# A change to a kernel

A Trainium2 kernel in Tile. Each change is traced through the code before it is run; then its result is given, and at the end why.

## The inputs

From the reference program:

~~~python
D_MODEL = 1024
BATCH = 1
SEQ = 512
DEPTH = 2
N_A_LAYERS = DEPTH // 2
N_B_LAYERS = DEPTH - N_A_LAYERS
CONV_WIDTH = 3
D_FF = 2816
N_HEADS = 8
QK_NOPE_DIM = 128
QK_ROPE_DIM = 64
V_HEAD_DIM = 128
Q_LORA_RANK = 512
KV_LORA_RANK = 256
ROPE_THETA = 10000.0
RMS_EPS = 1e-6
Q_BLOCK = 128
kernel_name = "yoco_shortconv_mla_convffn_trunk"
_drawn_inputs = setup_inputs
def setup_inputs(seed: int = 0) -> dict:
    key = jax.random.key(seed)
    ks = jax.random.split(key, 24)
    f32 = jnp.float32
    def w(k, shape, fan_in):
        return jax.random.normal(k, shape, f32) * (fan_in ** -0.5)
    def gain(k, shape):
        return 1.0 + 0.02 * jax.random.normal(k, shape, f32)
    return {
        "x": jax.random.normal(ks[0], (BATCH, SEQ, D_MODEL), f32),
        "a_mix_norm": gain(ks[1], (N_A_LAYERS, D_MODEL)),
        "a_w_in": w(ks[2], (N_A_LAYERS, D_MODEL, 3 * D_MODEL), D_MODEL),
        "a_conv": w(ks[3], (N_A_LAYERS, CONV_WIDTH, D_MODEL), CONV_WIDTH),
        "a_w_out": w(ks[4], (N_A_LAYERS, D_MODEL, D_MODEL), D_MODEL),
        "b_mix_norm": gain(ks[5], (N_B_LAYERS, D_MODEL)),
        "b_w_dq": w(ks[6], (N_B_LAYERS, D_MODEL, Q_LORA_RANK), D_MODEL),
        "b_q_norm": gain(ks[7], (N_B_LAYERS, Q_LORA_RANK)),
        "b_w_uq": w(ks[8], (N_B_LAYERS, Q_LORA_RANK, N_HEADS * (QK_NOPE_DIM + QK_ROPE_DIM)), Q_LORA_RANK),
        "b_w_o": w(ks[9], (N_B_LAYERS, N_HEADS * V_HEAD_DIM, D_MODEL), N_HEADS * V_HEAD_DIM),
        "kv_in_norm": gain(ks[10], (D_MODEL,)),
        "w_dkv": w(ks[11], (D_MODEL, KV_LORA_RANK + QK_ROPE_DIM), D_MODEL),
        "kv_norm": gain(ks[12], (KV_LORA_RANK,)),
        "w_ukv": w(ks[13], (KV_LORA_RANK, N_HEADS * (QK_NOPE_DIM + V_HEAD_DIM)), KV_LORA_RANK),
        "ffn_norm": gain(ks[14], (DEPTH, D_MODEL)),
        "ffn_w_up": w(ks[15], (DEPTH, D_MODEL, 2 * D_FF), D_MODEL),
        "ffn_conv": w(ks[16], (DEPTH, CONV_WIDTH, 2 * D_FF), CONV_WIDTH),
        "ffn_w_down": w(ks[17], (DEPTH, D_FF, D_MODEL), D_FF),
        "final_norm": gain(ks[18], (D_MODEL,)),
    }
def setup_inputs(seed=0):
    import zlib
    import numpy as np
    out = dict(_drawn_inputs(seed))
    spreads = {}
    factors = {'b_mix_norm': 8.0,
     'b_q_norm': 8.0,
     'kv_in_norm': 8.0,
     'kv_norm': 8.0,
     'ffn_norm': 3.442,
     'final_norm': 2.9}
    for name, (base, spread) in spreads.items():
        noise = np.random.default_rng([zlib.crc32(name.encode()), seed]).standard_normal(out[name].shape)
        drawn = base * np.exp(spread * noise) if base else spread * noise
        out[name] = __import__('jax').numpy.asarray(drawn.astype(out[name].dtype))
    for name, factor in factors.items():
        out[name] = (out[name] * factor).astype(out[name].dtype)
    return out
~~~

## The kernel

This version passes the check below. Parts that the changes do not touch are left out, as marked.

~~~python
from contextlib import ExitStack
import numpy as np
import concourse.bass as bass
import concourse.tile as tile
from concourse import mybir
from concourse.masks import make_identity
from concourse._compat import with_exitstack
F32 = mybir.dt.float32
F32R = mybir.dt.float32r
AF = mybir.ActivationFunctionType
ALU = mybir.AluOpType
AX = mybir.AxisListType
P = 128
T = 512
D = 1024
# ... lines 16 to 24 stand in the diff
CB = 8
NEG = -3.0e38
G_MIX, G_FFN, G_KV, G_B, G_Q, G_C = 0, 8, 24, 32, 40, 44
C_A = 46
C_F = C_A + 24
NV = C_F + 2 * 3 * 2 * NFF
ORDER = [("v", 0), ("v", 1), ("r", 0), ("p", 0), ("r", 1), ("p", 1)]
for _h in range(NH):
    ORDER += [("s", _h)] + ([("a", _h - 1)] if _h else [])
    if _h < 6:
        ORDER += [("p", _h + 2)]
    elif _h == 6:
        ORDER += [("w", 1, 4, 8)]
    else:
        ORDER += [("w", 2, 4, 6)]
    ORDER += [("t", _h)]
# ... lines 41 to 89 stand in the diff
    ident = cp.tile([P, P], F32, name="ident")
    make_identity(nc, ident)
    ones_f = cp.tile([P, P], F32, name="ones_f")
    nc.gpsimd.memset(ones_f, 1.0)
    ones = cp.tile([P, P], F32R, name="ones")
    V.tensor_copy(ones, ones_f)
    S.activation(ones_f, ones_f, AF.Copy)
    def col(c):
        return pv[:, c:c + 1]
    def mm3(ps, w, a, start, stop):
        (wh, wl), (ah, al) = w, a
# ... lines 101 to 108 stand in the diff
                mid()
            mm3(ps, W.take(), a, i == 0, i == n - 1)
        return ps
    def pair(pool, tag, bufs):
        return (pool.tile([P, T], F32R, tag=tag + "H", name=nm(tag + "H"), bufs=bufs),
                pool.tile([P, T], F32R, tag=tag + "L", name=nm(tag + "L"), bufs=bufs))
    def split(pool, tag, bufs, src, gain=None):
        hi, lo = pair(pool, tag, bufs)
        if gain is None:
            S.activation(hi, src, AF.Copy)
            V.tensor_tensor(lo, src, hi, op=ALU.subtract)
        else:
            S.activation(hi, src, AF.Copy, scale=gain)
            V.scalar_tensor_tensor(lo, src, gain, hi, op0=ALU.mult, op1=ALU.subtract)
        return hi, lo
    class Norm:
        def __init__(self):
            self.acc = ap_.tile([P, T], F32, tag="acc", name=nm("acc"), bufs=1)
            self.n = 0
        def add(self, src):
            if self.n == 0:
                S.activation(self.acc, src, AF.Square)
            else:
                sq = ap_.tile([P, T], F32, tag="sq", name=nm("sq"), bufs=2)
# ... lines 133 to 143 stand in the diff
            d = ap_.tile([P, T], F32, tag="sq", name=nm("nd"), bufs=2)
            for b in range(4):
                bs = slice(b * P, b * P + P)
                V.tensor_tensor_reduce(out=d[:, bs], in0=ps[:, bs], in1=ident, scale=1.0, scalar=0.0,
                                       op0=ALU.mult, op1=ALU.add, accum_out=c[:, b:b + 1])
            v, t, r, e = (c[:, 4 * i:4 * i + 4] for i in range(4))
            V.tensor_scalar(v, v, 1.0 / (self.n * P), EPS, op0=ALU.mult, op1=ALU.add)
            S.activation(t, v, AF.Sqrt)
            V.reciprocal(r, t)
            V.tensor_tensor(t, v, r, op=ALU.mult)
            V.tensor_tensor(t, t, r, op=ALU.mult)
            V.tensor_scalar(t, t, -0.5, 1.5, op0=ALU.mult, op1=ALU.add)
            V.tensor_tensor(r, r, t, op=ALU.mult)
            rh = ap_.tile([P, 4], F32R, tag="nh", name=nm("nh"), bufs=2)
            S.activation(rh, r, AF.Copy)
            V.tensor_tensor(e, r, rh, op=ALU.subtract)
            self.d, self.r = [], ap_.tile([P, T], F32, tag="rstd", name=nm("rstd"), bufs=2)
            for x in (rh.bitcast(F32), e):
                d = ap_.tile([P, T], F32R, tag="sq", name=nm("nd"), bufs=2)
# ... lines 163 to 170 stand in the diff
    def conv(pool, tag, src, c, step, bufs=2):
        o = pool.tile([P, T], F32, tag=tag, name=nm(tag), bufs=bufs)
        S.activation(o, src, AF.Copy, scale=col(c + 2 * step))
        V.scalar_tensor_tensor(o[:, 1:], src[:, :T - 1], col(c + step), o[:, 1:], op0=ALU.mult, op1=ALU.add)
        V.scalar_tensor_tensor(o[:, 2:], src[:, :T - 2], col(c), o[:, 2:], op0=ALU.mult, op1=ALU.add)
        return o
    def scaled(pool, tag, ps, r, bufs=2):
# ... lines 178 to 209 stand in the diff
            nc.sync.dma_start(t, xT[len(h)])
# ... lines 211 to 285 stand in the diff
        nc.sync.dma_start(mask, tabs[2])
        nc.sync.dma_start(ct, tabs[0:2].rearrange("n p t -> p n t"))
        nc.sync.dma_start(sg, sign)
        cos, sin = (ct[:, i, :] for i in range(2))
        pd = [bank() for _ in range(3)]
        hb = []
# ... lines 292 to 298 stand in the diff
                norm.spread()
                rstd = norm.r
        hg = hb
        cn, norm = [], Norm()
# ... lines 303 to 306 left out
        ks = at.tile([P, T], F32, tag="tm", name="ks", bufs=5)
# ... lines 308 to 326 left out
        vs, kro = {}, []
        def values(half):
            wv = [W.take(4) for _ in range(2)]
            for tb in range(4):
                ps = bank()
                for k in range(2):
                    (wh, wl), (ch, cl) = wv[k], ckv[k]
                    ts_ = slice(tb * P, tb * P + P)
# ... lines 335 to 341 stand in the diff
                G.tensor_tensor(kr, kr, cos, op=ALU.mult)
                G.tensor_tensor(ks, ks, sin, op=ALU.mult)
                V.scalar_tensor_tensor(kr, ks, sg, kr, op0=ALU.mult, op1=ALU.add)
                kro.extend(split(at, "kr", 1, kr))
        qr = []
        def rope(half):
            pa, pb = gemm(ql), gemm(ql, None if half else normq.spread)
            a, b = (scaled(at, "tm", ps, normq.r, 5) for ps in (pa, pb))
            t, u = (at.tile([P, T], F32, tag="tm", name=nm("rp"), bufs=5) for _ in range(2))
            G.tensor_tensor(u, b, sin, op=ALU.mult)
            V.tensor_tensor(t, a, cos, op=ALU.mult)
            V.tensor_tensor(a, a, sin, op=ALU.mult)
# ... lines 354 to 360 stand in the diff
                    nc.sync.dma_start(q[32 * r:32 * r + 32, :].bitcast(F32), s[32 * i:32 * i + 32, :].bitcast(F32))
                qr.append(q)
        qk, es, pts, os_, sums = {}, {}, {}, {}, {}
        def project(hd):
            pk, pq = gemm(ckv), gemm(ql)
# ... lines 366 to 368 left out
        def scores(hd):
            kn, qn = qk.pop(hd)
# ... lines 371 to 388 left out
        def turn(hd):
            pts[hd] = pt = [at.tile([P, 1664], F32R, tag=f"pt{i}", name=nm("pt"), bufs=1) for i in range(2)]
            for i in range(4):
# ... lines 392 to 395 left out
                src = tp[:, :n].rearrange("p (j c) -> p j c", c=P)
# ... lines 397 to 399 left out
        def attend(hd):
            ps, pt = bank(), pts.pop(hd)
            for j in range(4):
                vh, vl = (x[:, (hd % 4) * P:(hd % 4) * P + P] for x in vs[j, hd // 4])
                ph, pl = (x[:, 512 * j:384 * j + 512] for x in pt)
                o = ps[:, j * P:]
# ... lines 406 to 427 stand in the diff
                for k in range(4):
                    PE.transpose(tp[tb][:, k * P:k * P + P], h[4 * half + k][:, tb * P:tb * P + P], ident)
            for tb in range(4):
                r[tb, half] = ap_.tile([P, T], F32, tag="h", name=nm("r"), bufs=KD)
# ... lines 432 to 567 stand in the diff
    parts = [c(i["a_mix_norm"][0]), c(i["ffn_norm"][0]), c(i["ffn_norm"][1]), c(i["kv_in_norm"]),
             c(i["b_mix_norm"][0]), c(i["b_q_norm"][0]), c(i["kv_norm"]), c(i["a_conv"][0]),
             c(i["ffn_conv"][0]), c(i["ffn_conv"][1])]
    return np.ascontiguousarray(np.concatenate(parts, axis=1))
def _tables():
# ... lines 573 to 578 left out
    return np.stack([np.tile(c, (4, 1)), np.tile(s, (4, 1)), mask]).astype(f)
def kernel(**inputs):
# ... lines 581 to 592 left out
    args = [nc.dram_tensor(k, a.shape, F32, kind="ExternalInput").ap() for k, a in arrays.items()]
    args.append(nc.dram_tensor("out", (T, D), F32, kind="ExternalOutput").ap())
# ... lines 595 to 598 left out
~~~

## The check

Each version is built for the chip and then run in the instruction-level simulator with its race detector on. The run must end, and the outputs must be finite and agree with the reference within bounds. A version can fail by a data race, a semaphore race, a deadlock, NaN or inf, wrong values, a read of memory that it has not written, or a refusal by the build. The simulator fills memory that was never written with NaN and refuses most reads of bytes that still belong to an earlier tile. Tile gives a tile its slot at its first write; tiles of one tag take their slots in the order in which the code first writes them, while other ready work may be reordered; a deadlock over slots is found when the kernel is built.

## Change 1, to the kernel above

~~~diff
--- before.py
+++ after.py
@@ -16,9 +16,12 @@
 KD = D // P
 DFF = 2816
 NFF = DFF // P
-SPLIT = 11
-AHEAD = 2
-POOL = range(106, 122, 2)
+FFN = [("p", 0), ("p", 1), ("p", 2), ("p", 3), ("Q", 4), ("Q", 6), ("D", 0, 0, 2), ("p", 8), ("Q", 9), ("Q", 11),
+       ("p", 13), ("Q", 14), ("D", 1, 0, 2), ("Q", 16), ("p", 18), ("Q", 19), ("D", 2, 0, 1), ("p", 21),
+       ("D", 2, 1, 2), ("D", 3, 0, 2)]
+PARTS = [(0, 6), (6, 14), (14, 18), (18, 22)]
+HID = 8
+POOL = {"W11", "W12", "S1", "W22", "S3"}
 NH = 8
 EPS = 1e-6
 SCALE = 192 ** -0.5
@@ -41,49 +44,195 @@
     ORDER += {3: [("w", 0, 0, 4)], 4: [("w", 0, 4, 8)], 5: [("w", 1, 0, 4)], 6: [("w", 2, 0, 4)],
               7: [("w", 2, 6, 8)]}.get(_h, [])
 ORDER += [("a", 7), ("w", 3, 0, 8)]
+def slots():
+    out, open_ = [], None
+    for what, *a in FFN:
+        if what == "Q":
+            out.append(("P1", a[0]))
+            if open_ is not None:
+                out += [("P4", open_), ("P3", open_), ("P6", a[0]), ("P2", a[0]), ("P5", a[0]), ("P7", a[0])]
+            else:
+                out += [("P2", a[0]), ("P6", a[0]), ("P5", a[0]), ("P7", a[0])]
+            open_ = a[0]
+        else:
+            out.append((what, *a))
+            if open_ is not None:
+                out += [("P4", open_), ("P3", open_)]
+                open_ = None
+    return out
+PROD = {"P1": ("W11", "B", True, 0), "P2": ("W12", "A", True, 2), "P6": ("S2", "B", False, 6),
+        "P5": ("S1", "C", True, 4), "P7": ("S3", "B", False, 5), "P4": ("W22", "B", False, 7),
+        "P3": ("S4", "C", False, 3)}
+class Plan:
+    def __init__(self):
+        self.kinds, self.loads, self.part, self.open, self.j = [], [], [], 0, None
+    def plain(self, blocks):
+        for b in blocks:
+            self.part.append(b)
+            if len(self.part) == CB:
+                self.kinds.append(("plain", []))
+                self.loads.append(self.part)
+                self.part = []
+    def cols(self, name, m, ks):
+        self.plain((name, k, m) for k in ks)
+    def prod(self, p, name, j):
+        assert not self.part
+        kind = PROD[p][0]
+        new = {"W11": ["11", "21"] + ["22"] * (not self.open), "W12": ["12"],
+               "W22": ["22"] * (self.open > 1)}.get(kind, [])
+        self.open += {"W11": 1, "S4": -1}.get(kind, 0)
+        self.kinds.append((kind, new))
+        j = {"W22": self.j}.get(kind, j)
+        self.j = j
+        for r in new:
+            row, half = int(r[0]) - 1, int(r[1]) - 1
+            self.loads.append([(name, 2 * i + half, row * NFF + j + s) for s in range(2) for i in range(KD // 2)])
+def plan():
+    p = Plan()
+    for k in range(KD):
+        for t in (1, 2, 0):
+            p.cols("win", t * KD, [k])
+    for m in range(1, KD):
+        for t in (1, 2, 0):
+            p.cols("win", t * KD + m, range(KD))
+    for m in range(KD):
+        p.cols("wout", m, range(KD))
+    def ffn(layer):
+        for what, j, *h in slots():
+            if what == "p":
+                p.cols(f"up{layer}", j, range(KD))
+                p.cols(f"up{layer}", NFF + j, range(KD))
+            elif what == "D":
+                for half in range(*h):
+                    if layer == 0:
+                        for m in range(4 * half, 4 * half + 4):
+                            p.cols("dn0", m, range(*PARTS[j]))
+                    else:
+                        for k in range(*PARTS[j]):
+                            p.plain(("dn1", k, 4 * half + c) for c in range(4))
+            else:
+                p.prod(what, f"up{layer}", j)
+    ffn(0)
+    for k in range(KD):
+        p.plain(("wd", k, m) for m in range(3))
+    for m in range(4):
+        p.cols("wq", m, range(KD))
+    for what, n, *ms in ORDER:
+        if what == "v":
+            for k in range(2):
+                p.plain(("wv", k, m) for m in range(4 * n, 4 * n + 4))
+        elif what == "r":
+            for m in range(2):
+                p.cols("rope", 2 * n + m, range(4))
+        elif what == "p":
+            p.cols("wk", n, range(2))
+            p.cols("qn", n, range(4))
+        elif what == "w":
+            for m in range(*ms):
+                p.cols("wo", m, (2 * n, 2 * n + 1))
+    ffn(1)
+    assert not p.part
+    return p
 class Weights:
     def __init__(self, nc, pool, src, prefetch):
         self.nc, self.pool, self.src = nc, pool, src
-        self.n = src.shape[0]
-        self.raw, self.ready, self.pos, self.prefetch = [], [], 0, prefetch
-    def load(self, a=0, z=CB):
+        self.kinds = plan().kinds
+        self.n = len(self.kinds)
+        self.raw, self.ready, self.done, self.pos, self.prefetch = 0, [], 0, 0, prefetch
+        self.first, self.groups, self.extra = [], [], None
+    def tile(self, tag, d, pool=None, bufs=3):
+        return (pool or self.pool).tile([P, CB * P], d, tag=tag, name=f"{tag}{self.raw}_{len(self.ready)}", bufs=bufs)
+    def load(self, t, a=0, z=CB):
+        s = slice(a * P, z * P)
+        self.nc.sync.dma_start(t[:, s], self.src[self.raw][:, s])
+        if z == CB:
+            self.raw += 1
+        return t
+    def raw_tile(self):
+        return self.tile("wraw", F32)
+    def spare(self, role):
+        return self.tile("x" + role, F32, self.extra, 1)
+    def split(self, raw, a=0, z=CB, engine=None):
         if a == 0:
-            c = len(self.raw)
-            self.raw.append([self.pool.tile([P, CB * P], d, tag=t, name=f"{t}{c}", bufs=3)
-                             for t, d in (("wraw", F32), ("whi", F32R), ("wlo", F32R))])
-        s = slice(a * P, z * P)
-        self.nc.sync.dma_start(self.raw[-1][0][:, s], self.src[len(self.raw) - 1][:, s])
-    def split(self, a=0, z=CB):
-        if a == 0:
-            self.ready.append(self.raw[len(self.ready)])
-        raw, hi, lo = (t[:, a * P:z * P] for t in self.ready[-1])
+            self.ready.append((self.tile("whi", F32R), self.tile("wlo", F32R)))
+        hi, lo = (t[:, a * P:z * P] for t in self.ready[-1])
+        raw = raw[:, a * P:z * P]
         self.nc.scalar.activation(hi, raw, AF.Copy)
-        e = self.nc.gpsimd if len(self.ready) in POOL else self.nc.vector
-        e.tensor_tensor(lo, raw, hi, op=ALU.subtract)
+        (engine or self.nc.vector).tensor_tensor(lo, raw, hi, op=ALU.subtract)
+    def prepare(self):
+        c = len(self.ready)
+        (kind, new), V, G = self.kinds[c], self.nc.vector, self.nc.gpsimd
+        e = G if kind in POOL or c in POOL else V
+        if kind == "W11":
+            self.groups.append({})
+        g = self.groups[0 if kind in ("W22", "S4") else -1] if self.groups else None
+        if kind != "W22":
+            for r in new:
+                g[r] = self.load(self.raw_tile() if r == "11" else self.spare(r))
+        if kind == "plain":
+            raw = self.first.pop(0) if self.first else self.load(self.raw_tile())
+        elif kind == "S2":
+            g["s3"], g["s2"] = self.spare("s3"), self.spare("s2")
+            V.tensor_tensor(g["s3"], g["11"], g["21"], op=ALU.add)
+            V.tensor_tensor(g["s2"], g["s3"], g["22"], op=ALU.add)
+            raw = g["s2"]
+        elif kind == "S1":
+            raw = g["21"]
+            self.sum(raw, g["22"])
+        elif kind == "S3":
+            raw = g["s3"]
+        elif kind == "S4":
+            raw = g["s2"]
+            self.sum(raw, g["12"])
+            self.groups.pop(0)
+        else:
+            raw = g[kind[1:]]
+        self.split(raw, engine=e)
+        if kind == "W22":
+            for r in new:
+                self.groups[-1][r] = self.load(self.spare(r))
+    def sum(self, a, b):
+        self.nc.vector.tensor_tensor(a, a, b, op=ALU.add)
+    def ahead(self):
+        while len(self.ready) < min(self.n, self.done + 1 + self.prefetch):
+            self.prepare()
     def take(self, n=1):
-        c, o = divmod(self.pos, CB)
-        assert o + n <= CB
-        while len(self.ready) < min(self.n, c + 1 + self.prefetch):
-            if len(self.raw) == len(self.ready):
-                self.load()
-            self.split()
+        o = self.pos
+        assert o + n <= CB and self.kinds[self.done][0] == "plain"
+        self.ahead()
+        hi, lo = self.ready[self.done]
         self.pos += n
-        raw, hi, lo = self.ready[c]
+        if self.pos == CB:
+            self.pos, self.done = 0, self.done + 1
         return hi[:, o * P:(o + n) * P], lo[:, o * P:(o + n) * P]
+    def chunk(self, kind):
+        assert self.pos == 0 and self.kinds[self.done][0] == kind
+        self.ahead()
+        self.done += 1
+        return self.ready[self.done - 1]
 @with_exitstack
 def trunk(ctx: ExitStack, tc: tile.TileContext, xT, wst, pvec, tabs, sign, gfin, out):
     nc = tc.nc
     V, S, G, PE = nc.vector, nc.scalar, nc.gpsimd, nc.tensor
-    cp = ctx.enter_context(tc.tile_pool(name="cp", bufs=1))
-    wp = ctx.enter_context(tc.tile_pool(name="wp", bufs=1))
-    ap_ = ctx.enter_context(tc.tile_pool(name="ap", bufs=1))
-    pp = ctx.enter_context(tc.tile_pool(name="pp", bufs=8, space=bass.MemoryType.PSUM))
+    def open_(name, side):
+        p = tc.tile_pool(name=name, bufs=1, side=side, reuse_waits="tile")
+        return p, p.__enter__()
+    def close(p):
+        p[0].__exit__(None, None, None)
+    cp = ctx.enter_context(tc.tile_pool(name="cp", bufs=1, side="left"))
+    wp = ctx.enter_context(tc.tile_pool(name="wp", bufs=1, side="left"))
+    ap_ = ctx.enter_context(tc.tile_pool(name="ap", bufs=1, side="left"))
+    pp = ctx.enter_context(tc.tile_pool(name="pp", bufs=4, space=bass.MemoryType.PSUM))
     uid = [0]
     def nm(s):
         uid[0] += 1
         return f"{s}_{uid[0]}"
-    def bank():
-        return pp.tile([P, T], F32, tag="ps", name=nm("ps"))
+    turn_ = [0]
+    def bank(tag=None):
+        if tag is None:
+            turn_[0] ^= 1
+            tag = f"p{turn_[0]}"
+        return pp.tile([P, T], F32, tag=tag, name=nm("ps"), bufs=4)
     W = Weights(nc, wp, wst, 2)
     pv = cp.tile([P, NV], F32, name="pv")
     G.dma_start(pv[:, :G_FFN], pvec[:, :G_FFN])
@@ -101,8 +250,8 @@
         PE.matmul(ps, wh, ah, start=start, stop=False)
         PE.matmul(ps, wh, al, start=False, stop=False)
         PE.matmul(ps, wl, ah, start=False, stop=stop)
-    def gemm(slabs, mid=None):
-        ps = bank()
+    def gemm(slabs, mid=None, tag=None):
+        ps = bank(tag)
         n = len(slabs)
         for i, a in enumerate(slabs):
             if mid and i == n // 2:
@@ -133,11 +282,11 @@
                 S.activation(sq, src, AF.Square)
                 V.tensor_tensor(self.acc, self.acc, sq, op=ALU.add)
             self.n += 1
-        def sums(self):
+        def sums(self, tag=None):
             hi, lo = (ap_.tile([P, T], F32R, tag="sq", name=nm("na"), bufs=2) for _ in range(2))
             S.activation(hi, self.acc, AF.Copy)
             V.tensor_tensor(lo, self.acc, hi, op=ALU.subtract)
-            ps = bank()
+            ps = bank(tag)
             PE.matmul(ps, ones, hi, start=True, stop=False)
             PE.matmul(ps, ones, lo, start=False, stop=True)
             c = ap_.tile([P, 16], F32, tag="nc", name=nm("nc"), bufs=2)
@@ -163,8 +312,8 @@
                 for b in range(4):
                     V.tensor_scalar(d[:, b * P:b * P + P], ident, x[:, b:b + 1], None, op0=ALU.mult)
                 self.d.append(d)
-        def spread(self):
-            ps = bank()
+        def spread(self, tag=None):
+            ps = bank(tag)
             for i, d in enumerate(self.d):
                 PE.matmul(ps, ones, d, start=i == 0, stop=i == 1)
             S.activation(self.r, ps, AF.Copy)
@@ -178,32 +327,134 @@
         o = pool.tile([P, T], F32, tag=tag, name=nm(tag), bufs=bufs)
         V.tensor_tensor(o, ps, r, op=ALU.mult)
         return o
-    def ups(fp, layer, j0, j1, hg, rstd, between=None):
-        hid = []
-        def rest(j, pss):
-            cs = []
-            for u in range(2):
-                n = scaled(fp, f"gn{u}", pss[u], rstd[0])
-                cs.append(conv(fp, f"gc{u}", n, C_F + layer * 6 * NFF + u * NFF + j, 2 * NFF))
-            S.activation(cs[0], cs[0], AF.Silu)
-            V.tensor_tensor(cs[0], cs[0], cs[1], op=ALU.mult)
-            hid.append(split(fp, "hid", SPLIT + AHEAD + 1, cs[0]))
-        for j in range(j0, j1):
-            mid = norm.sums if rstd[0] is None and j > j0 else None
-            pss = [gemm(hg, mid), gemm(hg)]
-            if rstd[0] is None and j == j0:
-                first = pss
-                continue
-            if mid:
-                norm.spread()
-                rstd[0] = norm.r
-                rest(j - 1, first)
-            rest(j, pss)
-            if between and j0 + 1 < j < j0 + 4:
-                between(j - j0 - 2)
-        return hid
+    def start_x(xp):
+        return [tuple(xp.tile([P, 8 * 256], F32R, tag="x" + t, name=nm("x" + t), bufs=KD // 2) for t in "HL")
+                for _ in range(KD // 2)]
+    def slab(x, k, c):
+        hi, lo = (t[:, (k % 2) * T:(k % 2) * T + T] for t in x[k // 2])
+        S.activation(hi, h[k], AF.Copy, scale=col(c + k))
+        V.scalar_tensor_tensor(lo, h[k], col(c + k), hi, op0=ALU.mult, op1=ALU.subtract)
+        return hi, lo
+    def ffn(fp, layer, x, rstd, down, between=None):
+        c0, q = G_FFN + layer * KD, 256
+        hid, pend, acc, first = {}, [], {}, []
+        hg = [tuple(t[:, (k % 2) * T:(k % 2) * T + T] for t in x[k // 2]) for k in range(KD)]
+        def work(n):
+            for _ in range(min(n, len(pend))):
+                pend.pop(0)()
+        def sums(i):
+            v, w = (fp.tile([P, 4 * q], F32, tag="xs", name=nm("xs"), bufs=3) for _ in range(2))
+            for k in (2 * i, 2 * i + 1):
+                S.activation(v[:, (k % 2) * T:(k % 2) * T + T], h[k], AF.Copy, scale=col(c0 + k))
+            x11, x12, x21, x22 = (v[:, b * q:b * q + q] for b in range(4))
+            t1, t3, n2, t4 = (w[:, b * q:b * q + q] for b in range(4))
+            V.tensor_tensor(t1, x11, x12, op=ALU.subtract)
+            V.tensor_tensor(t3, x22, x12, op=ALU.subtract)
+            V.scalar_tensor_tensor(n2, t1, -1.0, x22, op0=ALU.mult, op1=ALU.subtract)
+            V.scalar_tensor_tensor(t4, n2, -1.0, x21, op0=ALU.mult, op1=ALU.subtract)
+            hi, lo = (t[:, 4 * q:] for t in x[i])
+            S.activation(hi, w, AF.Copy)
+            V.tensor_tensor(lo, w, hi, op=ALU.subtract)
+        def tail(j, g, u):
+            def conv1(src, n):
+                c = C_F + layer * 6 * NFF + n * NFF + j
+                o = bank("p1")
+                S.activation(o, src, AF.Copy, scale=col(c + 4 * NFF))
+                V.scalar_tensor_tensor(o[:, 1:], src[:, :T - 1], col(c + 2 * NFF), o[:, 1:], op0=ALU.mult, op1=ALU.add)
+                V.scalar_tensor_tensor(o[:, 2:], src[:, :T - 2], col(c), o[:, 2:], op0=ALU.mult, op1=ALU.add)
+                return o
+            def one():
+                sg = fp.tile([P, T], F32, tag="sg", name=nm("sg"), bufs=1)
+                S.activation(sg, conv1(g, 0), AF.Silu)
+                cell.append(sg)
+            def two():
+                o = conv1(u, 1)
+                V.tensor_tensor(o, o, cell[0], op=ALU.mult)
+                hid[j] = split(fp, "hid", HID, o)
+            cell = []
+            pend.extend([one, two])
+        def pair(j, pss):
+            xs = fp.tile([P, 2, T], F32, tag="xs", name=nm("xs"), bufs=3)
+            for n in range(2):
+                V.tensor_tensor(xs[:, n], pss[n], rstd[0], op=ALU.mult)
+            tail(j, xs[:, 0], xs[:, 1])
+        def product(p, j):
+            kind, b, begins, xb = PROD[p]
+            if b not in acc.setdefault(j, {}):
+                acc[j][b] = bank("p0")
+            ps, (wh, wl) = acc[j][b], W.chunk(kind)
+            for i in range(KD // 2):
+                ah, al = (t[:, xb * q:xb * q + q] for t in x[i])
+                for s in range(2):
+                    w = slice((s * KD // 2 + i) * P, (s * KD // 2 + i) * P + P)
+                    o, z = ps[:, s * q:s * q + q], i == KD // 2 - 1
+                    PE.matmul(o, wh[:, w], ah, start=begins and i == 0 and s == 0, stop=False, skip_group_check=True)
+                    PE.matmul(o, wh[:, w], al, start=False, stop=False, skip_group_check=True)
+                    PE.matmul(o, wl[:, w], ah, start=False, stop=z, skip_group_check=True)
+        def after(p, j):
+            a = acc[j]
+            def keep(tag):
+                a[tag] = fp.tile([P, T], F32, tag=tag, name=nm(tag), bufs=2 if tag == "kb" else 1)
+                S.activation(a[tag], a["B"], AF.Copy)
+            def out(n, half, src, sign):
+                o = a["x"][n][:, :, half * q:half * q + q]
+                r = rstd[0]
+                r = bass.AP(r.tensor, r.offset + half * q, [r.ap[0], [0, 2], [1, q]])
+                src = src.rearrange("p (s t) -> p s t", s=2)
+                if sign > 0:
+                    V.tensor_tensor(o, src, r, op=ALU.mult)
+                else:
+                    V.scalar_tensor_tensor(o, src, -1.0, r, op0=ALU.mult, op1=ALU.mult)
+            def add(b, tag):
+                t = fp.tile([P, T], F32, tag="ct", name=nm("ct"), bufs=1)
+                V.tensor_tensor(t, a[b], a[tag], op=ALU.add)
+                return t
+            if p == "P1":
+                keep("ka")
+            elif p == "P6":
+                keep("kb")
+            elif p == "P2":
+                a["x"] = [fp.tile([P, 2, T], F32, tag="xs", name=nm("xs"), bufs=3) for _ in range(2)]
+                out(0, 0, add("A", "ka"), 1)
+            elif p == "P7":
+                keep("kc")
+                out(1, 1, add("C", "kc"), -1)
+            elif p == "P4":
+                out(1, 0, a["B"], -1)
+            elif p == "P3":
+                out(0, 1, add("C", "kb"), 1)
+                for s in range(2):
+                    tail(j + s, a["x"][0][:, s], a["x"][1][:, s])
+        for what, j, *hs in slots():
+            if what == "p":
+                mid = (lambda: norm.sums("p0")) if rstd[0] is None and first else None
+                pss = [gemm(hg, mid, "p1")]
+                work(1)
+                pss.append(gemm(hg, None, "p1"))
+                if rstd[0] is None and not first:
+                    first.append((j, pss))
+                    continue
+                if mid:
+                    norm.spread("p0")
+                    rstd[0] = norm.r
+                    pair(*first[0])
+                    pend.extend(lambda i=i: sums(i) for i in range(KD // 2))
+                pair(j, pss)
+                if between and j in (2, 3):
+                    pend.append(lambda n=j - 2: between(n))
+                work(2)
+            elif what == "D":
+                for half in range(*hs):
+                    for _ in down(j, half, hid):
+                        work(1)
+            else:
+                product(what, j)
+                after(what, j)
+                work(1)
+        work(len(pend))
     h, hg = [], []
     norm = Norm()
+    hp = open_("hg0", "left")
     def load_x(n):
         for _ in range(n):
             t = ap_.tile([P, T], F32, tag="h", name=nm("h"), bufs=KD)
@@ -211,75 +462,91 @@
             h.append(t)
     def split_x(n):
         for _ in range(n):
-            hg.append(split(ap_, "hg", KD, h[len(hg)], col(G_MIX + len(hg))))
+            hg.append(split(hp[1], "hg", KD, h[len(hg)], col(G_MIX + len(hg))))
     warm = bank()
     for i in range(24):
         PE.matmul(warm[:, :P], ones, ones, start=True, stop=True)
+    w0 = [W.raw_tile() for _ in range(3)]
     load_x(1)
-    W.load(0, 3)
+    W.load(w0[0], 0, 3)
     load_x(1)
-    W.load(3, 8)
+    W.load(w0[0], 3, 8)
     load_x(1)
-    W.load()
+    W.load(w0[1])
     load_x(2)
-    W.load()
+    W.load(w0[2])
     load_x(3)
     nc.sync.dma_start(pv[:, G_FFN:], pvec[:, G_FFN:])
     split_x(1)
-    W.split(0, 3)
+    W.split(w0[0], 0, 3)
     split_x(1)
-    W.split(3, 8)
+    W.split(w0[0], 3, 8)
     split_x(1)
-    W.split()
+    W.split(w0[1])
     split_x(2)
-    W.split()
+    W.split(w0[2])
     split_x(3)
-    with tc.tile_pool(name="f0", bufs=1) as fp:
-        rstd = None
-        ys = []
-        def mix(m, pc, ph, pb):
-            cn = scaled(fp, "gn0", pc, rstd)
-            hn = scaled(fp, "gn1", ph, rstd)
-            V.tensor_tensor(cn, cn, hn, op=ALU.mult)
-            cc = conv(fp, "gc0", cn, C_A + m, KD)
-            bn = scaled(fp, "gc1", pb, rstd)
-            V.tensor_tensor(bn, bn, cc, op=ALU.mult)
-            ys.append(split(fp, "hid", SPLIT + AHEAD + 1, bn))
-        for m in range(KD):
-            if m == 0:
-                pc, ph, pb = (bank() for _ in range(3))
-                for k in range(KD):
-                    for ps in (pc, ph, pb):
-                        mm3(ps, W.take(), hg[k], k == 0, k == KD - 1)
-                for k in range(KD):
-                    norm.add(h[k])
-                first = pc, ph, pb
-                continue
-            pss = [(gemm(hg, norm.sums if m == 1 else None), gemm(hg), gemm(hg))]
-            if m == 1:
-                norm.spread()
-                rstd = norm.r
-                pss.insert(0, first)
-            for i, (pc, ph, pb) in enumerate(pss, m + 1 - len(pss)):
-                mix(i, pc, ph, pb)
-        norm, hg = Norm(), []
-        for m in range(KD):
-            ps = gemm(ys)
+    fpp = open_("f0", "right")
+    fp = fpp[1]
+    rstd = None
+    ys = []
+    def mix(m, pc, ph, pb):
+        cn = scaled(fp, "gn0", pc, rstd)
+        hn = scaled(fp, "gn1", ph, rstd)
+        V.tensor_tensor(cn, cn, hn, op=ALU.mult)
+        cc = conv(fp, "gc0", cn, C_A + m, KD)
+        bn = scaled(fp, "gc1", pb, rstd)
+        V.tensor_tensor(bn, bn, cc, op=ALU.mult)
+        ys.append(split(fp, "hid", KD, bn))
+    for m in range(KD):
+        if m == 0:
+            pc, ph, pb = (bank() for _ in range(3))
+            for k in range(KD):
+                for ps in (pc, ph, pb):
+                    mm3(ps, W.take(), hg[k], k == 0, k == KD - 1)
+            for k in range(KD):
+                norm.add(h[k])
+            first = pc, ph, pb
+            continue
+        pss = [(gemm(hg, norm.sums if m == 1 else None), gemm(hg), gemm(hg))]
+        if m == 1:
+            norm.spread()
+            rstd = norm.r
+            pss.insert(0, first)
+        for i, (pc, ph, pb) in enumerate(pss, m + 1 - len(pss)):
+            mix(i, pc, ph, pb)
+    close(hp)
+    xp = open_("x0", "left")
+    W.extra = xp[1]
+    norm, x = Norm(), start_x(xp[1])
+    for m in range(KD):
+        ps = gemm(ys)
+        V.tensor_tensor(h[m], ps, h[m], op=ALU.add)
+        slab(x, m, G_FFN)
+        norm.add(h[m])
+    close(fpp)
+    fpp = open_("f1", "right")
+    hp, hg = [], []
+    def down0(part, half, hid):
+        nonlocal norm
+        if part == 3 and half == 0:
+            close(xp)
+            hp.append(open_("hg1", "left"))
+            norm = Norm()
+        for m in range(4 * half, 4 * half + 4):
+            ps = gemm([hid[j] for j in range(*PARTS[part])])
             V.tensor_tensor(h[m], ps, h[m], op=ALU.add)
-            hg.append(split(ap_, "hg", KD, h[m], col(G_FFN + m)))
-            norm.add(h[m])
-        rstd, hid = [None], []
-        for part in range(2):
-            hid += ups(fp, 0, len(hid), SPLIT + AHEAD if part == 0 else NFF, hg, rstd)
-            if part == 1:
-                norm, hg = Norm(), []
-            for m in range(KD):
-                ps = gemm(hid[part * SPLIT:(part + 1) * SPLIT])
-                V.tensor_tensor(h[m], ps, h[m], op=ALU.add)
-                if part == 1:
-                    hg.append(split(ap_, "hg", KD, h[m], col(G_KV + m)))
-                    norm.add(h[m])
-    with tc.tile_pool(name="at", bufs=1) as at:
+            if part == 3:
+                hg.append(split(hp[0][1], "hg", KD, h[m], col(G_KV + m)))
+                norm.add(h[m])
+            yield
+    ffn(fpp[1], 0, x, [None], down0)
+    close(fpp)
+    hp = hp[0]
+    ao = open_("ao", "right")
+    aa = open_("at", "right")
+    at = aa[1]
+    if True:
         mask = at.tile([P, T], F32, name="mask")
         ct = at.tile([P, 2, T], F32, name="ct")
         sg = at.tile([P, 1], F32, name="sg")
@@ -292,7 +559,7 @@
         for k in range(KD):
             for ps in pd:
                 mm3(ps, W.take(), hg[k], k == 0, k == KD - 1)
-            hb.append(split(ap_, "hg", KD, h[k], col(G_B + k)))
+            hb.append(split(hp[1], "hg", KD, h[k], col(G_B + k)))
             if k == 3:
                 norm.sums()
             if k == 6:
@@ -335,7 +602,7 @@
                     PE.matmul(ps, ch[:, ts_], wh, start=k == 0, stop=False)
                     PE.matmul(ps, ch[:, ts_], wl, start=False, stop=False)
                     PE.matmul(ps, cl[:, ts_], wh, start=False, stop=k == 1)
-                vs[tb, half] = split(ap_, "hg", KD, ps)
+                vs[tb, half] = split(hp[1], "hg", KD, ps)
                 if half == 1 and tb == 0:
                     normq.sums()
             if half == 0:
@@ -354,7 +621,7 @@
             G.tensor_tensor(b, b, cos, op=ALU.mult)
             V.tensor_tensor(t, t, u, op=ALU.subtract)
             V.tensor_tensor(a, a, b, op=ALU.add)
-            s1, s2 = split(at, "o", 4, t), split(at, "o", 4, a)
+            s1, s2 = split(ao[1], "o", 4, t), split(ao[1], "o", 4, a)
             for i in range(4):
                 q = at.tile([P, T], F32R, tag="qr", name=nm("qr"), bufs=NH)
                 for r, s in enumerate((s1[0], s2[0], s1[1], s2[1])):
@@ -406,22 +673,29 @@
                 PE.matmul(o, vh, ph, start=j == 0, stop=False)
                 PE.matmul(o, vh, pl, start=False, stop=False)
                 PE.matmul(o, vl, ph, start=False, stop=j == 3)
-            os_[hd] = split(at, "o", 4, ps)
-        norm, hg = Norm(), []
+            os_[hd] = split(ao[1], "o", 4, ps)
+        norm = Norm()
         def output(g, m0, m1):
+            nonlocal aa, xp, x
+            if g == 3:
+                close(aa)
+                close(hp)
+                xp = open_("x1", "left")
+                W.extra, x = xp[1], start_x(xp[1])
             for m in range(m0, m1):
                 ps = gemm([os_[2 * g], os_[2 * g + 1]])
                 V.tensor_tensor(h[m], ps, h[m], op=ALU.add)
                 if g == 3:
-                    hg.append(split(ap_, "hg", KD, h[m], col(G_FFN + KD + m)))
+                    slab(x, m, G_FFN + KD)
                     norm.add(h[m])
         for what, *a in ORDER:
             {"v": values, "r": rope, "p": project, "s": scores, "t": turn, "a": attend, "w": output}[what](*a)
-    with tc.tile_pool(name="f1", bufs=1) as fp:
-        gf = fp.tile([P, D], F32, name="gf")
-        nc.sync.dma_start(gf, gfin.partition_broadcast(P))
-        rstd, hid, r = [None], [], {}
-        ss = [fp.tile([P, 8], F32, name=f"ss{tb}") for tb in range(4)]
+    close(ao)
+    fpp = open_("f2", "right")
+    fp = fpp[1]
+    if True:
+        fin, r = [], {}
+        ss = [ap_.tile([P, 8], F32, name=f"ss{tb}") for tb in range(4)]
         def residual(half):
             tp = [bank() for _ in range(4)]
             for tb in range(4):
@@ -432,136 +706,96 @@
                 S.activation(r[tb, half], tp[tb], AF.Copy)
         def store(tb):
             for i in range(2):
-                x, c = r[tb, i], ss[tb][:, 7:8]
+                x, c, gf = r[tb, i], ss[tb][:, 7:8], fin[0]
                 if i == 0 or tb == 2:
                     S.activation(x, x, AF.Copy, scale=c)
                 else:
                     V.scalar_tensor_tensor(x, x, c, gf[:, T:], op0=ALU.mult, op1=ALU.mult)
                 nc.sync.dma_start(out[tb * P:tb * P + P, i * T:i * T + T], x)
-        for part in range(2):
-            hid += ups(fp, 1, len(hid), SPLIT + AHEAD if part == 0 else NFF, hg, rstd, None if part else residual)
-            sl = hid[part * SPLIT:(part + 1) * SPLIT]
-            for half in range(2):
-                last = part == 1 and half == 1
-                ws = [None] * SPLIT
-                cuts = [[(0, T)]] * 4
+        def down1(part, half, hid):
+            ks = list(range(*PARTS[part]))
+            n, end = len(ks), part == len(PARTS) - 1
+            if end and half == 0:
+                close(xp)
+                fin.extend([open_("fin", "left")])
+                fin.insert(0, fin[0][1].tile([P, D], F32, name="gf"))
+                nc.sync.dma_start(fin[0], gfin.partition_broadcast(P))
+            gf, last = fin[0] if fin else None, end and half == 1
+            ws = [None] * n
+            cuts = [[(0, T)]] * 4
+            if last:
+                cuts = cuts[:3] + [[(0, T // 2), (T // 2, T)]]
+            ps = [[bank() for _ in c] for c in cuts]
+            def step(tb, k, i):
+                a, z = cuts[tb][i]
+                (wh, wl), (ah, al) = (x[:, a:z] for x in ws[k]), (x[:, tb * P:tb * P + P] for x in hid[ks[k]])
+                o = ps[tb][i][:, :z - a]
+                PE.matmul(o, ah, wh, start=k == 0, stop=False)
+                PE.matmul(o, ah, wl, start=False, stop=False)
+                PE.matmul(o, al, wh, start=False, stop=k == n - 1)
+            nk = 0 if last else n
+            for k in range(nk):
+                ws[k] = W.take(4)
+                for tb in range(4):
+                    for i in range(len(cuts[tb])):
+                        step(tb, k, i)
+                yield
+            for k in range(nk, n):
+                ws[k] = W.take(4)
+            for tb in range(4):
+                x, c = r[tb, half], [ss[tb][:, i:i + 1] for i in range(8)]
+                for i, (a, z) in enumerate(cuts[tb]):
+                    for k in range(nk, n):
+                        step(tb, k, i)
+                    V.tensor_tensor(x[:, a:z], ps[tb][i][:, :z - a], x[:, a:z], op=ALU.add)
+                    if end:
+                        sq = ap_.tile([P, T], F32, tag="sq", name=nm("sq"), bufs=2)
+                        if len(cuts[tb]) == 1:
+                            S.activation(sq[:, a:z], x[:, a:z], AF.Square, accum_out=c[half + i])
+                        else:
+                            V.tensor_tensor_reduce(out=sq[:, a:z], in0=x[:, a:z], in1=x[:, a:z], scale=1.0,
+                                                   scalar=0.0, op0=ALU.mult, op1=ALU.add, accum_out=c[half + i])
+                if end and half == 0:
+                    V.tensor_tensor(x, x, gf[:, :T], op=ALU.mult)
+                    V.tensor_scalar(c[3], c[0], 1.0 / D, EPS, op0=ALU.mult, op1=ALU.add)
                 if last:
-                    cuts = cuts[:3] + [[(0, T // 2), (T // 2, T)]]
-                ps = [[bank() for _ in c] for c in cuts]
-                def step(tb, k, i):
-                    a, z = cuts[tb][i]
-                    (wh, wl), (ah, al) = (x[:, a:z] for x in ws[k]), (x[:, tb * P:tb * P + P] for x in sl[k])
-                    o = ps[tb][i][:, :z - a]
-                    PE.matmul(o, ah, wh, start=k == 0, stop=False)
-                    PE.matmul(o, ah, wl, start=False, stop=False)
-                    PE.matmul(o, al, wh, start=False, stop=k == SPLIT - 1)
-                nk = SPLIT - 5 if last else SPLIT
-                for k in range(nk):
-                    ws[k] = W.take(4)
-                    for tb in range(4):
-                        for i in range(len(cuts[tb])):
-                            step(tb, k, i)
-                for k in range(nk, SPLIT):
-                    ws[k] = W.take(4)
-                for tb in range(4):
-                    x, c = r[tb, half], [ss[tb][:, i:i + 1] for i in range(8)]
-                    for i, (a, z) in enumerate(cuts[tb]):
-                        for k in range(nk, SPLIT):
-                            step(tb, k, i)
-                        V.tensor_tensor(x[:, a:z], ps[tb][i][:, :z - a], x[:, a:z], op=ALU.add)
-                        if part == 1:
-                            sq = ap_.tile([P, T], F32, tag="sq", name=nm("sq"), bufs=2)
-                            if len(cuts[tb]) == 1:
-                                S.activation(sq[:, a:z], x[:, a:z], AF.Square, accum_out=c[half + i])
-                            else:
-                                V.tensor_tensor_reduce(out=sq[:, a:z], in0=x[:, a:z], in1=x[:, a:z], scale=1.0,
-                                                       scalar=0.0, op0=ALU.mult, op1=ALU.add, accum_out=c[half + i])
-                    if part == 1 and half == 0:
-                        V.tensor_tensor(x, x, gf[:, :T], op=ALU.mult)
-                        V.tensor_scalar(c[3], c[0], 1.0 / D, EPS, op0=ALU.mult, op1=ALU.add)
-                    if last:
-                        for i in range(len(cuts[tb])):
-                            V.scalar_tensor_tensor(c[3], c[1 + i], 1.0 / D, c[3], op0=ALU.mult, op1=ALU.add)
-                        S.activation(c[4], c[3], AF.Sqrt)
-                        V.reciprocal(c[5], c[4])
-                        V.scalar_tensor_tensor(c[6], c[5], c[5], c[3], op0=ALU.mult, op1=ALU.mult)
-                        V.tensor_scalar(c[6], c[6], -0.5, 1.5, op0=ALU.mult, op1=ALU.add)
-                        V.tensor_tensor(c[7], c[5], c[6], op=ALU.mult)
-                        if tb == 2:
-                            G.tensor_tensor(x, x, gf[:, T:], op=ALU.mult)
-                        store(tb)
-    assert W.pos == W.n * CB
+                    for i in range(len(cuts[tb])):
+                        V.scalar_tensor_tensor(c[3], c[1 + i], 1.0 / D, c[3], op0=ALU.mult, op1=ALU.add)
+                    S.activation(c[4], c[3], AF.Sqrt)
+                    V.reciprocal(c[5], c[4])
+                    V.scalar_tensor_tensor(c[6], c[5], c[5], c[3], op0=ALU.mult, op1=ALU.mult)
+                    V.tensor_scalar(c[6], c[6], -0.5, 1.5, op0=ALU.mult, op1=ALU.add)
+                    V.tensor_tensor(c[7], c[5], c[6], op=ALU.mult)
+                    if tb == 2:
+                        G.tensor_tensor(x, x, gf[:, T:], op=ALU.mult)
+                    store(tb)
+            yield
+        ffn(fp, 1, x, [None], down1, residual)
+    close(fpp)
+    close(fin[1])
+    assert W.done == W.n
 def _blocks(w):
     k, m = w.shape
     return w.reshape(k // P, P, m // P, P).transpose(0, 2, 1, 3)
 def _stream(i):
-    out = []
-    def cols(b, m, ks):
-        out.extend(b[k, m] for k in ks)
-    win = _blocks(i["a_w_in"][0])
-    for k in range(KD):
-        for t in (1, 2, 0):
-            cols(win, t * KD, [k])
-    for m in range(1, KD):
-        for t in (1, 2, 0):
-            cols(win, t * KD + m, range(KD))
-    wout = _blocks(i["a_w_out"][0])
-    for m in range(KD):
-        cols(wout, m, range(KD))
-    def ups(b, lo, hi):
-        for j in range(lo, hi):
-            cols(b, j, range(KD))
-            cols(b, NFF + j, range(KD))
-    up, dn = _blocks(i["ffn_w_up"][0]), _blocks(i["ffn_w_down"][0])
-    ups(up, 0, SPLIT + AHEAD)
-    for m in range(KD):
-        cols(dn, m, range(SPLIT))
-    ups(up, SPLIT + AHEAD, NFF)
-    for m in range(KD):
-        cols(dn, m, range(SPLIT, NFF))
     wd = i["w_dkv"]
-    wd = _blocks(np.concatenate([wd[:, :256], wd[:, 256:], wd[:, 256:]], axis=1))
-    for k in range(KD):
-        out.extend(wd[k])
-    wq = _blocks(i["b_w_dq"][0])
-    for m in range(4):
-        cols(wq, m, range(KD))
     ukv = i["w_ukv"].reshape(256, NH, 2, P)
-    wk = _blocks(ukv[:, :, 0].reshape(256, D))
-    wv = _blocks(ukv[:, :, 1].reshape(256, D))
     uq = i["b_w_uq"][0].reshape(512, NH, 192)
     rope = uq[:, :, 128:].reshape(512, 2, 4, 2, 32).transpose(0, 1, 3, 2, 4).reshape(512, 512)
-    rope = _blocks(rope)
-    qn = _blocks(uq[:, :, :128].reshape(512, D))
-    wo = _blocks(i["b_w_o"][0])
-    for what, n, *ms in ORDER:
-        if what == "v":
-            for k in range(2):
-                out.extend(wv[k, 4 * n:4 * n + 4])
-        elif what == "r":
-            for m in range(2):
-                cols(rope, 2 * n + m, range(4))
-        elif what == "p":
-            cols(wk, n, range(2))
-            cols(qn, n, range(4))
-        elif what == "w":
-            for m in range(*ms):
-                cols(wo, m, (2 * n, 2 * n + 1))
-    up, dn = _blocks(i["ffn_w_up"][1]), _blocks(i["ffn_w_down"][1])
-    def downs(part):
-        for half in range(2):
-            for k in range(part * SPLIT, (part + 1) * SPLIT):
-                out.extend(dn[k, 4 * half:4 * half + 4])
-    ups(up, 0, SPLIT + AHEAD)
-    downs(0)
-    ups(up, SPLIT + AHEAD, NFF)
-    downs(1)
-    n = len(out)
-    assert n % CB == 0
-    a = np.empty((n // CB, P, CB, P), np.float32)
-    for b, x in enumerate(out):
-        a[b // CB, :, b % CB] = x
-    return a.reshape(n // CB, P, CB * P)
+    b = {
+        "win": i["a_w_in"][0], "wout": i["a_w_out"][0],
+        "up0": i["ffn_w_up"][0], "up1": i["ffn_w_up"][1], "dn0": i["ffn_w_down"][0], "dn1": i["ffn_w_down"][1],
+        "wd": np.concatenate([wd[:, :256], wd[:, 256:], wd[:, 256:]], axis=1), "wq": i["b_w_dq"][0],
+        "wk": ukv[:, :, 0].reshape(256, D), "wv": ukv[:, :, 1].reshape(256, D),
+        "rope": rope, "qn": uq[:, :, :128].reshape(512, D), "wo": i["b_w_o"][0],
+    }
+    b = {k: _blocks(w) for k, w in b.items()}
+    loads = plan().loads
+    a = np.empty((len(loads), P, CB, P), np.float32)
+    for c, blocks in enumerate(loads):
+        for o, (name, k, m) in enumerate(blocks):
+            a[c, :, o] = b[name][k, m]
+    return a.reshape(len(loads), P, CB * P)
 def _vectors(i):
     def c(v):
         return np.asarray(v).reshape(-1, P).T
~~~

### Trace

1. Hunks in order.
   - Constants: `FFN`, `PARTS`, `HID = 8`, and a named `POOL`.
   - `slots`, `PROD` and `plan` define the weight stream.
   - `Weights`: `wraw/whi/wlo` keep 3 slots; `spare` tiles `xs3,xs2,x21,x22,x12` get 1 slot each.
   - Pools get sides. PSUM becomes tags `p0`, `p1` with 4 banks each. `sums` and `spread` take a tag.
   - `ups` becomes `ffn` with seven products per `Q` entry and deferred tails.
   - The head is restructured; `hg` and `o` move to other pools.
   - `down0` and `down1` become generators; `_stream` uses `plan().loads`.

2. Algebra. Weights are 11, 12 (gate, even/odd k) and 21, 22 (up). The sums are t1=x11-x12, t3=x22-x12, n2=x12-x11-x22, t4=x11-x12+x22-x21.
   - C11 = 11·x11 + 12·x21: `ka` plus A, correct.
   - `kb` = 11·x11+(11+21+22)·n2. C = (21+22)·t1 + (12+s2)·x22. The x22 terms of s2 cancel, s2·(x12-x11) remains, and (21+22)(x11-x12) removes all but 11·(x12-x11). The total is 11·x12+12·x22, correct.
   - `kc` adds (11+21)·t3. With C = P5 alone: the x22 terms give -22, the x12 terms give 11+21+22-11-21-21-22 = -21, and x11 cancels. Negated, this is 21·x12+22·x22, correct.
   - B plus 22·t4, negated: `kc` is 11·x11-(11+21+22)x11+(21+22)x12+..., and 22·t4 leaves -21·x11-22·x21, correct.

3. Indices. The load is `(name, 2*i+half, row*NFF+j+s)`, and the matmul takes block `s*4+i` with x[i], whose block xb is even k for 0,1 and odd k for 2,3. They match.

4. PSUM bits. `start` is set only at i==0, s==0. Does s=1 overwrite or add? The Trainium skill (PSUM page) says first_mm clears the bits of the whole 2 KiB bank on its quadrants, so columns 256..511 have clear bits and are overwritten by their first matmul. P6, P7 and P4 then add to B; P3 adds to C. ACT's `keep` copies do not change bits. On hardware a mid-group read is allowed when synchronised, and Tile orders it; these product matmuls pass `skip_group_check=True`.

5. Weight order. Q4 prepares W11 (loads 11,21,22), W12, S2, S1, S3. Q6's W11 loads 11,21 because `open` is 1. Then W22(4) splits and loads 22 for `self.j`=6; S4(4) pops group 0; S2(6) uses the new 22. Slot 21: the old tile's last reader is S1(4), before W11(6). Slot 12: S4(4) precedes W12(6). s2: S4(4) precedes S2(6). `plan` appends in that same order. For p13 before P4(11), `open` is 1 and nothing is loaded; `groups[0]` is correct.

6. Head. `load(w0[0],0,3)` does not advance `raw`, and `(3,8)` does. Three loads and three splits give `ready`=3, so the first `take` continues at chunk 3 or less. The three `w0` tiles share the name `wraw0_0`; whether a name must be unique is not shown, so nothing rests on it.

7. Are the sums written before their first use? After p1, pend is o0,t0,s0..s3,o1,t1, and `work(2)` takes o0,t0. p2 takes s0, then s1,s2. p3 takes s3, then o1,t1. Q4's first sum use is P6, after s3.

8. `xs`, 3 slots. At s1, X1 and X2 are live and v,w need two: four in all. Is that a deadlock? X1 is freed by o1,t1, later in code. They need `sg`, two p1 banks and `hid`. Before them in p1 order come only p3's two gemms, which fit the 4 banks with o1 and t1. So o1 and t1 are ready work that may be moved ahead; X1 goes free and w gets its slot. s2 and s3 then hold X2, v, w: three. For Q4, X3 plus x0,x1 is three. Q6's x1 is written after t5, and p13 with x0,x1(11) is three.

9. p0 with `residual(1)`. Pend before Q4 is o2,t2,b0,o3,t3,b1, so b1 runs after P1(6). Live in p0 are B4, C4, B6, and b1 needs two p0 banks for one free. Its r tiles also wait for all transposes of h[4..7]. Can B4 be freed? P4(4) writes the existing B4, its weights are already split ahead, and `out(1,0)` writes `x[1]`, which has its slot. None of it depends on b1, so it is ready and frees B4 for the transpose.

10. `hid`, 8 slots. D0 needs 0..5; t5 ran by P5(6). D1 needs 6..13; t12 runs at P6(14): exactly 8. Before D2's second half, 14..21 are live: 8. D3's hid 21 is written by `work` inside D2's four or more yields.

11. Banks elsewhere. `down1` uses 2+2 banks beside B and C: p0 holds 4. Mix m=1 uses eight alternating banks, 4 and 4. Layer start: four gemms in p1, norm banks in p0.

12. Space with `f1` and `x0` open, in bytes.
    - f1: xs 12288, sg 2048, ka 2048, kb 4096, kc 2048, ct 2048, hid 32768 = 57344.
    - x pool 65536 + spares 20480 = 86016. wp 36864.
    - ap_: h 16384, acc 2048, sq 4096, rstd 4096, small about 300 = about 26920.
    - cp: about 1344+1536 = 2880.
    - Total about 210024 against about 208 KiB. These pools fit by about 2,800 bytes, if the omitted lines add no tile in cp.

13. Lifetimes and closes. x0 closes at part 3 half 0, after p21 and the last product. `W.extra` is replaced before layer 1's first W11. `at` and `hg1` close after `("a",7)`; `os_` lives in `ao`. `fin` is [tile, pool], so `fin[0]` and `fin[1]` are as used.

14. Operands. Conv output in PSUM is fp32; each VectorE op has one PSUM input (`o` with SBUF src, A/C with `ka/kb/kc`). GpSimd touches only SBUF. The stepped `bass.AP` of rstd is [P,2 step 0,256], inside the row, matching `src`'s shape.

15. No fault is established. The riskiest accesses are the slot waits of steps 8 and 9, closed by o1/t1 and P4(4) being ready independently of the blocked tiles. Next is the tight space of step 12. The forecast is a pass, with a slot deadlock as the main residual risk.

Verdict before the run: it passes the check (chance of passing: 75 in 100).

### Result

The version passed the check. It also gave the right result on a Trainium2 chip.

## Why change 1 passed

A near version deadlocked:

~~~text
DeadlockException: Deadlock detected!
Tile ps_194_1576 (needed by I-1577, InstMatmult from kernel.py::308) is waiting for a slot of tag 'p1' of pool 'pp' (bufs=4); all of that tag's slots are held by ps_176_1418, ps_178_1449, ps_180_1480, ps_192_1545.
Tile whi40_39_1645 (needed by I-1647, InstActivation from kernel.py::157) is waiting for a slot of tag 'whi' of pool 'wp' (bufs=3); all of that tag's slots are held by whi37_36_1483, whi38_37_1548, whi39_38_1604.
Tile wraw48_52_2173 (needed by I-2174, InstDMACopy from kernel.py::144) is waiting for a slot of tag 'wraw' of pool 'wp' (bufs=3); all of that tag's slots are held by wraw39_39_1643, wraw40_40_1697, wraw44_45_1912.
[cut]
~~~

From that version to this one (the hunks that bear on the fault; 8 others are left out):

~~~diff
--- before.py
+++ after.py
@@ -200,5 +207,5 @@
         return hi[:, o * P:(o + n) * P], lo[:, o * P:(o + n) * P]
     def chunk(self, kind):
-        assert self.pos == 0 and self.kinds[self.done] == kind
+        assert self.pos == 0 and self.kinds[self.done][0] == kind
         self.ahead()
         self.done += 1
@@ -221,7 +228,10 @@
         uid[0] += 1
         return f"{s}_{uid[0]}"
+    turn_ = [0]
     def bank(tag=None):
-        uid[0] += 1
-        return pp.tile([P, T], F32, tag=tag or f"p{uid[0] % 2}", name=nm("ps"), bufs=4)
+        if tag is None:
+            turn_[0] ^= 1
+            tag = f"p{turn_[0]}"
+        return pp.tile([P, T], F32, tag=tag, name=nm("ps"), bufs=4)
     W = Weights(nc, wp, wst, 2)
     pv = cp.tile([P, NV], F32, name="pv")
@@ -273,9 +283,9 @@
                 V.tensor_tensor(self.acc, self.acc, sq, op=ALU.add)
             self.n += 1
-        def sums(self):
+        def sums(self, tag=None):
             hi, lo = (ap_.tile([P, T], F32R, tag="sq", name=nm("na"), bufs=2) for _ in range(2))
             S.activation(hi, self.acc, AF.Copy)
             V.tensor_tensor(lo, self.acc, hi, op=ALU.subtract)
-            ps = bank()
+            ps = bank(tag)
             PE.matmul(ps, ones, hi, start=True, stop=False)
             PE.matmul(ps, ones, lo, start=False, stop=True)
@@ -303,6 +313,6 @@
                     V.tensor_scalar(d[:, b * P:b * P + P], ident, x[:, b:b + 1], None, op0=ALU.mult)
                 self.d.append(d)
-        def spread(self):
-            ps = bank()
+        def spread(self, tag=None):
+            ps = bank(tag)
             for i, d in enumerate(self.d):
                 PE.matmul(ps, ones, d, start=i == 0, stop=i == 1)
@@ -418,5 +428,5 @@
         for what, j, *hs in slots():
             if what == "p":
-                mid = norm.sums if rstd[0] is None and first else None
+                mid = (lambda: norm.sums("p0")) if rstd[0] is None and first else None
                 pss = [gemm(hg, mid, "p1")]
                 work(1)
~~~

The change could most easily have broken at the start of each `ffn`. Until `rstd[0]` exists, blocks 0 and 1 keep four gate/up results, all from `gemm(hg, ..., "p1")`. They fill the four `p1` slots and are released only when `pair` multiplies them by `rstd[0]`. That value needs the bank inside `spread`. The passing version calls `norm.sums("p0")` and `norm.spread("p0")`, and no product has taken a `p0` bank yet.

The near version shows the other case. Its `bank` chose `p{uid[0] % 2}` from a counter that every `nm` call also moves. Counting names on from ps_180:
- `sums` takes two `na` names, so its own bank is ps_184, on an odd count (`p1`).
- Six more names follow, so the last gemm's bank is ps_192.
- `spread` then counts to 193, which is odd, and asks for ps_194 in `p1`.

The message says exactly this: ps_194, needed by I-1577 (InstMatmult), waits on `p1`, held by ps_176, ps_178, ps_180 and ps_192. These wait for `rstd`, which waits for ps_194. The `whi` and `wraw` lines are likely followers, since weights stay held by matmuls that cannot proceed; the message is cut.

The slot rule comes from the message and the code. Eight further hunks between the two versions are not printed, and whether any of them is also needed is not run.

The trace in hindsight. Step 11 decided it, in one clause: "four gemms in p1, norm banks in p0". It gives the right placement but does not say that the four banks wait for `spread`, so it misses the cycle.

Step 2 is false at "(21+22)x12": B at `kc` holds (11+21+22)-(11+21) = 22 times x12. Its final line, -21·x11-22·x21, is right.

Step 10 is loose at "Before D2's second half, 14..21 are live". Seven are written by then, 14..20. Block 21 is written by `work` inside that half, as the step's next sentence says, and makes the eighth, so the bound of 8 holds.

The result settles the waits left open in steps 8 and 9, where later work must free `xs` and `p0` slots. It also settles the unproved tile name in step 6, and that the pools fit in SBUF.

To carry over. When PSUM banks are divided among tags, count for each tag the results held until a norm factor exists, and check that the banks computing that factor come from a tag with a free slot, not one picked by the parity of a shared name counter.
